# A change to a kernel

A Trainium2 kernel in raw Bass. Each change is traced through the code before it is run; then its result is given, and at the end why.

## The inputs

From the reference program:

~~~python
D_MODEL = 1024
BATCH = 1
SEQ = 1024
DEPTH = 1
DEC_BATCH = 8
DEC_SEQ = 1
PAST_LEN = 8192
PAGE_SIZE = 128
MIX_WIDTH = D_MODEL
A_WIDTH = 3 * MIX_WIDTH // 8
A_HEADS = 4
A_HEAD_DIM = A_WIDTH // A_HEADS
CHUNK = 128
B_WIDTH = 3 * MIX_WIDTH // 8
B_BLOCKS = 8
B_BLOCK_DIM = B_WIDTH // B_BLOCKS
CONV_WIDTH = 4
LRU_C = 8.0
C_WIDTH = MIX_WIDTH - A_WIDTH - B_WIDTH
C_HEADS = 4
C_HEAD_DIM = C_WIDTH // C_HEADS
N_MEM = 256
IN_WIDTH = 3 * A_WIDTH + 2 * B_WIDTH + 2 * C_WIDTH
EPS = 1e-6
kernel_name = "hymba_gmlp_rglru_memxattn_step"
_drawn_inputs = setup_inputs
def setup_inputs(seed: int = 0) -> dict:
    key = jax.random.key(seed)
    ks = jax.random.split(key, 32)
    f32 = jnp.float32
    nrm = lambda k, s, sc: jax.random.normal(k, s, f32) * sc
    a_init = jax.random.uniform(ks[20], (DEPTH, B_WIDTH), f32, 0.9, 0.999)
    return {
        "x_prompt": nrm(ks[0], (BATCH, SEQ, D_MODEL), 1.0),
        "x_sample": nrm(ks[1], (DEC_BATCH, DEC_SEQ, D_MODEL), 1.0),
        "mem_prompt": nrm(ks[2], (BATCH, N_MEM, D_MODEL), 1.0),
        "cache_mem_k": nrm(ks[3], (DEPTH, DEC_BATCH, N_MEM, C_HEADS, C_HEAD_DIM), 1.0),
        "cache_mem_v": nrm(ks[4], (DEPTH, DEC_BATCH, N_MEM, C_HEADS, C_HEAD_DIM), 1.0),
        "state_conv": nrm(ks[5], (DEPTH, DEC_BATCH, CONV_WIDTH - 1, B_WIDTH), 1.0),
        "state_h": nrm(ks[6], (DEPTH, DEC_BATCH, B_WIDTH), 0.5),
        "g_pre": 1.0 + nrm(ks[7], (DEPTH, D_MODEL), 0.02),
        "g_post": 1.0 + nrm(ks[8], (DEPTH, D_MODEL), 0.02),
        "w_in": nrm(ks[9], (DEPTH, D_MODEL, IN_WIDTH), D_MODEL ** -0.5),
        "w_out": nrm(ks[10], (DEPTH, MIX_WIDTH, D_MODEL), MIX_WIDTH ** -0.5),
        "g_v": 1.0 + nrm(ks[11], (DEPTH, A_WIDTH), 0.02),
        "w_s": nrm(ks[12], (DEPTH, A_HEADS, CHUNK, CHUNK), CHUNK ** -0.5),
        "b_s": 1.0 + nrm(ks[13], (DEPTH, A_HEADS, CHUNK), 0.02),
        "w_conv": nrm(ks[14], (DEPTH, CONV_WIDTH, B_WIDTH), CONV_WIDTH ** -0.5),
        "b_conv": nrm(ks[15], (DEPTH, B_WIDTH), 0.01),
        "w_a": nrm(ks[16], (DEPTH, B_BLOCKS, B_BLOCK_DIM, B_BLOCK_DIM), B_BLOCK_DIM ** -0.5),
        "b_a": nrm(ks[17], (DEPTH, B_WIDTH), 0.01),
        "w_x": nrm(ks[18], (DEPTH, B_BLOCKS, B_BLOCK_DIM, B_BLOCK_DIM), B_BLOCK_DIM ** -0.5),
        "b_x": nrm(ks[19], (DEPTH, B_WIDTH), 0.01),
        "lru_lambda": jnp.log(a_init) - jnp.log1p(-a_init),
        "g_mem": 1.0 + nrm(ks[21], (DEPTH, D_MODEL), 0.02),
        "w_mk": nrm(ks[22], (DEPTH, D_MODEL, C_WIDTH), D_MODEL ** -0.5),
        "w_mv": nrm(ks[23], (DEPTH, D_MODEL, C_WIDTH), D_MODEL ** -0.5),
    }
def setup_inputs(seed=0):
    import zlib
    import numpy as np
    out = dict(_drawn_inputs(seed))
    spreads = {}
    factors = {'g_post': 38.735,
     'g_v': 25.641,
     'b_s': 45.084,
     'b_a': 22.797,
     'b_x': 8.0,
     'g_mem': 20.508,
     'cache_mem_k': 3.904,
     'cache_mem_v': 3.118}
    for name, (base, spread) in spreads.items():
        noise = np.random.default_rng([zlib.crc32(name.encode()), seed]).standard_normal(out[name].shape)
        drawn = base * np.exp(spread * noise) if base else spread * noise
        out[name] = __import__('jax').numpy.asarray(drawn.astype(out[name].dtype))
    for name, factor in factors.items():
        out[name] = (out[name] * factor).astype(out[name].dtype)
    return out
~~~

## The kernel

This version passes the check below. Parts that the changes do not touch are left out, as marked.

~~~python
from contextlib import ExitStack
import numpy as np
import concourse.bass as bass
from concourse import mybir
F = mybir.dt.float32
R = mybir.dt.float32r
ALU = mybir.AluOpType
ACT = mybir.ActivationFunctionType
AX = mybir.AxisListType
P = 128
DM = 1024
NT, NS = 1024, 8
TT = NT + NS
KT = DM // P
NG = 3
GN = TT // NG
NCH = NT // P
LASTC = TT - P
WF = 2 * P
NL = 32
EPS = 1e-6
NM, MT = 256, 2
NH, HD = 4, 64
AH, AD = 4, 96
AW = AH * AD
LRU_C = 8.0
T_Q, T_GC, T_XB, T_V, T_GA, T_GB, T_U, N_TILES = 0, 2, 4, 7, 10, 13, 16, 19
ATT0 = 4
PAR = {}
# ... lines 30 to 34 left out
N_PAR = _at
K_ORDER = [3, 4, 5, 6, 7, 0, 1, 2]
MIX_BANKS = (6, 7, 4)
GATE_PAIRS = [(0, 0), (1, 0), (0, 1), (1, 1), (2, 1), (1, 2), (2, 2)]
class Tally:
    def __init__(self, eng, sem):
        self.eng, self.sem, self.base, self.k = eng, sem, 0, 0
    def mark(self, ins):
        ins.then_inc(self.sem, 1)
        self.k += 1
    def wait(self):
        self.eng.wait_ge(self.sem, self.base + self.k)
    def link(self, ins):
        self.mark(ins)
        self.wait()
def build(nc, d):
    with ExitStack() as ctx:
        def sb(name, shape, dt=F):
            return ctx.enter_context(nc.sbuf_tensor(name, shape, dt))
        def sem(name):
            return ctx.enter_context(nc.semaphore(name))
# ... lines 56 to 65 left out
        ident, ones = sb("ident", [P, P]), sb("ones", [P, P])
        eps = sb("eps", [P, 1])
        attn = sb("attn", [P, NM])
        par = sb("par", [P, N_PAR])
        ssq, rstd = sb("ssq", [P, MT]), sb("rstd", [P, MT])
        ssv, rstdv = sb("ssv", [P, 36]), sb("rstdv", [P, 36])
        mx, negm = sb("mx", [P, 4]), sb("negm", [P, 4])
# ... lines 73 to 79 left out
        ps = ctx.enter_context(nc.psum_tensor("ps", [P, 8, 512], F))
        with nc.sbuf_tensor("mixT", [P, KT, TT], F) as mixT, \
             nc.sbuf_tensor("zT", [P, 11, TT], F) as zT, \
             nc.sbuf_tensor("x_ring", [P, 2, TT], F) as x_ring, \
             nc.sbuf_tensor("probsT", [P, TT], F) as probsT:
# ... lines 85 to 89 left out
        def over(name, at, shape):
            nonlocal filled
            if at > filled:
                sb(f"gap_{name}", [P, at - filled])
            filled = at + int(np.prod(shape[1:]))
            return sb(name, shape, R)
# ... lines 96 to 115 left out
        x_s, y_s = zT[0:NL, 8, 0:DM], kv[0:NL, :, :]
        y_out = zf[:, 5 * TT:5 * TT + 2 * DM].rearrange("p (c n) -> p c n", c=2)
        g_post = zf[:, 7 * TT:7 * TT + DM]
        s_r, s_i, s_th = zT[:, 0, :], probs[:, :], probsT[:, :]
        s_a2, s_sig = x_ring[:, 0, :], x_ring[:, 1, :]
# ... lines 121 to 125 left out
        def wo_source(n):
            if n in (0, 1, 7):
                return w_stage[:, n % 7, :]
            return wo_early[:, n - 2, :] if n < 6 else zT[:, 0, 0:DM]
        def pc(name, i=0, n=1):
            return par[:, PAR[name] + i:PAR[name] + i + n]
# ... lines 132 to 144 left out
        const_set, w_masked, wlo_done, qc_done, xsq_done, whi_done, xhi_done = map(sem, (
            "const_set", "w_masked", "wlo_done", "qc_done", "xsq_done", "whi_done", "xhi_done"))
        xlo_done, memg_done, root_done, xsum_done, rstdB_done = map(sem, (
            "xlo_done", "memg_done", "root_done", "xsum_done", "rstdB_done"))
        kvp_done, kv_done, kTp_done, khi_done, klo_done, vhi_done, vlo_done = map(sem, (
            "kvp_done", "kv_done", "kTp_done", "khi_done", "klo_done", "vhi_done", "vlo_done"))
# ... lines 151 to 161 left out
        q_done = sem("q_done")
        y_half, ysq_half, yg_half, y_last, x_free = map(sem, ("y_half", "ysq_half", "yg_half", "y_last", "x_free"))
        (oshi_done, os_done, ys_done, yslo_done, ysum_done, yssq_done, ysroot_done, ys_ready,
         xs_in) = map(sem, (
# ... lines 166 to 184 left out
        def _(sp):
            def load_w(m, slot):
                sp.dma_start(w_stage[:, slot, :], d["w_tiles"][m]).then_inc(w_in[slot], 16)
            def load_cache(n):
                if n >= 6:
                    sp.wait_ge(cache_read, n - 5)
                src = d["kcT"][n] if n < NS else d["vc"][n - NS]
                sp.dma_start(cache_ring[:, n % 6, :], src).then_inc(c_in[n % 6], 16)
# ... lines 193 to 242 left out
            def load_wo(n):
                sp.dma_start(wo_source(n), d["w_out"][K_ORDER[n]]).then_inc(wo_in[n], 16)
# ... lines 245 to 256 left out
            def load_x(c0, slot):
                sp.dma_start(x_ring[:, slot, 0:DM], d["x_all"][bass.ds(c0, P), :]).then_inc(x_in[slot], 16)
# ... lines 259 to 262 left out
            sp.wait_ge(cache_read, 2 * NS)
            sp.dma_start(g_post, d["g_post"].partition_broadcast(P)).then_inc(gpost_in, 16)
            sp.wait_ge(wo_done, 1)
            load_wo(7)
            with sp.Fori(0, 3) as i:
                for v in range(2):
                    u = 1 - v
                    sp.wait_ge(y_ready, i * 2 + (v + 1))
                    sp.dma_start(d["o_y"][bass.ds(i * (2 * P) + v * P, P), :], y_out[:, u, :]).then_inc(y_stored[u], 16)
                    load_x(i * (2 * P) + (2 + v) * P, u)
            sp.wait_ge(ys_ready, 1)
            sp.dma_start(d["o_y"][NT:TT, :], y_s[NL - NS:NL].rearrange("p a b -> p (a b)")).then_inc(ys_stored, 16)
            sp.wait_ge(y_ready, 7)
            sp.dma_start(d["o_y"][6 * P:7 * P, :], y_out[:, 1, :]).then_inc(y_stored[1], 16)
            for n in range(2):
                half = slice(n * 512, (n + 1) * 512)
                sp.wait_ge(y_last, n + 1)
                sp.dma_start(d["o_y"][7 * P:NT, half], y_out[:, 0, half]).then_inc(y_stored[0], 16)
            sp.wait_ge(y_stored[0], 16 * 5)
            sp.wait_ge(y_stored[1], 16 * 4)
# ... lines 283 to 288 left out
        def _(pe):
            def parts(g, slot, k, cols, x, bank):
                wk = slice(k * P, (k + 1) * P)
                for n, (w, xx) in enumerate(((w_hi, x_hi), (w_hi, x_lo), (w_lo, x_hi))):
                    last = pe.matmul(ps[:, bank, 0:GN], w[:, slot, wk], xx[:, k, cols],
                                     start=(x == 0 and n == 0), stop=(x == KT - 1 and n == 2))
                return last
            def gemm(m, g, slot, between=None):
                if g == 0:
                    pe.wait_ge(wlo_done, m + 1)
                pe.wait_ge(z_used, g + 1 if isinstance(m, int) and m == 2 else m * 3 + (g - 2))
                last_use = isinstance(m, int) and m == N_TILES - 1 and g == NG - 1
                for x, k in enumerate(K_ORDER if last_use else range(KT)):
                    last = parts(g, slot, k, slice(g * GN, (g + 1) * GN), x, g)
                    if between and x < KT - 1:
                        between(x)
                    if last_use and x < KT - 1:
                        last.then_inc(x_free, 1)
                last.then_inc(z_done, 1)
            def start_tiles(m, k):
                if m == 0 and k == 0:
                    pe.wait_ge(wfirstlo_done, 1)
                elif (m, k) in ((0, WF // P), (1, 0)):
                    pe.wait_ge(wlo_done, m + 1)
                if m == 0:
                    pe.wait_ge(xlo_done, k + 1)
                for g in range(NG):
                    last = parts(g, m, k, slice(g * GN, (g + 1) * GN), k, 3 * m + g)
                    if k == KT - 1:
                        last.then_inc(z_done, 1)
            for k in range(KT):
                start_tiles(0, k)
                if k in (2, 4, 6):
                    start_tiles(1, k // 2 - 1)
            for k in range(3, KT):
                start_tiles(1, k)
            gemm(2, 0, 0)
            pe.wait_ge(xsum_done, KT - 1)
            pe.wait_ge(const_set, 4)
            pe.wait_ge(z_used, 6)
            for g in range(NG):
                pe.matmul(ps[:, 5 + g, 0:GN], ones[:, :], probs[:, g * GN:(g + 1) * GN],
                          start=True, stop=True).then_inc(rstdp_done, 1)
            gemm(2, 1, 0)
            gemm(2, 2, 0)
            for k in range(KT):
                pe.wait_ge(mlo_done, k // 2 + 1)
                pe.wait_ge(wmlo_done, k // 2 + 1)
                for mt in range(MT):
                    for n, (a, w) in enumerate(((memT_hi, w_mem_hi), (memT_lo, w_mem_hi),
                                                (memT_hi, w_mem_lo))):
                        last = pe.matmul(ps[:, 3 + mt, :], a[:, k, mt * P:(mt + 1) * P], w[:, k, :],
                                         start=(k == 0 and n == 0), stop=(k == KT - 1 and n == 2))
            last.then_inc(kvp_done, 1)
            gemm(3, 0, 1)
            pe.wait_ge(kv_done, 2)
            pe.wait_ge(root_done, 3)
            for t in range(2):
                for mt in range(MT):
                    last = pe.transpose(ps[:, 5, t * NM + mt * P:t * NM + (mt + 1) * P],
                                        kv[:, mt, t * P:(t + 1) * P], ident[:, :])
            last.then_inc(kTp_done, 1)
            gemm(3, 1, 1)
            gemm(3, 2, 1)
            pe.wait_ge(khi_done, 4)
            pe.wait_ge(klo_done, 4)
            pe.wait_ge(vlo_done, 1)
            with pe.Fori(0, 4) as i:
                for u in range(2):
                    m, s = i * 2 + (ATT0 + u), i * 2 + u
                    pe.wait_ge(qc_done, s * 2 + 2)
                    for t in range(2):
                        for hh in range(2):
                            out = ps[:, 3 + hh, t * NM:(t + 1) * NM]
                            pe.matmul(out, q_st[:, u, hh, t, :], k_hh[:, hh, t, :], start=True, stop=False)
                            last = pe.matmul(out, q_st[:, u, hh, t, :], k_ll[:, hh, t, :], start=False, stop=True)
                            if t == 1:
                                last.then_inc(sc_done, 1)
                    gemm(m, 0, u)
                    for b in range(2):
                        pe.wait_ge(p_done, s * 4 + (2 + 2 * b))
                        for n in range(4):
                            last = pe.transpose(ps[:, 5 + b, n * P:(n + 1) * P],
                                                probs[:, (4 * b + n) * P:(4 * b + n + 1) * P], ident[:, :])
                        last.then_inc(pTp_done, 1)
                    gemm(m, 1, u)
                    for h in range(NH):
                        if h % 2 == 0:
                            pe.wait_ge(pTlo_done, s * 2 + (h // 2 + 1))
                        for mt in range(MT):
                            pT = slice((2 * h + mt) * P, (2 * h + mt + 1) * P)
                            pe.matmul(ps[:, 7, h * 2 * HD:(h + 1) * 2 * HD], probsT_hi[:, pT], v_hl[:, mt, h, :],
                                      start=(mt == 0), stop=(mt == 1), skip_group_check=True)
                            last = pe.matmul(ps[:, 7, h * 2 * HD:h * 2 * HD + HD], probsT_lo[:, pT],
                                             v_hl[:, mt, h, 0:HD], start=False, stop=True,
                                             skip_group_check=True)
                    last.then_inc(pv_done, 1)
                    gemm(m, 2, u)
                    pe.wait_ge(attn_done, s + 1)
                    for t in range(2):
                        last = pe.transpose(ps[:, 7, t * P:(t + 1) * P],
                                            attn[:, t * P:(t + 1) * P], ident[:, :])
                    last.then_inc(attnT_done, 1)
            def gates(j, g):
                for gate in range(2):
                    n = (j * 3 + g) * 2 + gate
                    if n >= 3:
                        pe.wait_ge(gate_used, n - 2)
                    pairs = [(x, kin) for x, (kin, out) in enumerate(GATE_PAIRS) if out == j]
                    if n == 8:
                        pe.wait_ge(sp_exp, 1)
                    cols, bank = slice(g * GN, (g + 1) * GN), 3 + n % 3
                    x = GATE_PAIRS.index((j, j))
# ... lines 402 to 409 left out
            def col0(c):
                return min(c * P, LASTC)
# ... lines 412 to 415 left out
            def v_transpose(c):
                if c == 1:
                    pe.wait_ge(c_done, 8)
                if c >= 2:
                    pe.wait_ge(vt_used, c - 1)
                for j in range(3):
                    last = pe.transpose(ps[:, 6 + c % 2, j * P:(j + 1) * P],
                                        zT[:, 5 + j, col0(c):col0(c) + P], ident[:, :])
                last.then_inc(vt_done, 1)
# ... lines 425 to 430 left out
            def sample_scores(n):
                pe.wait_ge(c_in[n % 6], 16 * (n // 6 + 1))
                for mt in range(MT):
                    for t in range(2):
                        last = pe.matmul(ps[:, 5, mt * 32 + n * NH:mt * 32 + (n + 1) * NH],
                                         cache_ring[:, n % 6, t * NM + mt * P:t * NM + (mt + 1) * P],
                                         qb[:, t, n, :], start=(t == 0), stop=(t == 1))
                last.then_inc(cache_read, 1)
            def sample_values(n):
                part = NS + n
                pe.wait_ge(c_in[part % 6], 16 * (part // 6 + 1))
                for t in range(2):
                    at = (t * NS + n) * NH
                    for mt in range(MT):
                        last = pe.matmul(ps[:, 7, at:at + NH],
                                         cache_ring[:, part % 6, mt * NM + t * P:mt * NM + (t + 1) * P],
                                         pT_s[:, mt, n * NH:(n + 1) * NH], start=(mt == 0), stop=(mt == 1))
                last.then_inc(cache_read, 1)
            pe.wait_ge(qb_done, 4)
            for g in range(NG):
                def between(x):
                    if x in (2, 5):
                        sample_scores(3 * g - 1 + x // 3)
# ... lines 454 to 458 left out
            def spatial(c):
                pe.wait_ge(vn_done, c // 4 + 1)
                pe.wait_ge(vt_used if c < 2 else mix_done, 9 if c < 2 else c - 1)
                for h in range(AH):
                    last = pe.matmul(ps[:, 6 + c % 2, h * AD:(h + 1) * AD], wsT[:, h, :],
                                     v_tok[:, c, h * AD:(h + 1) * AD], start=True, stop=True)
                last.then_inc(sp_done, 1)
# ... lines 466 to 508 left out
            def project(c, u, first=False):
                pe.wait_ge(o_done, c + 1)
                for x, k in enumerate(K_ORDER):
                    if first:
                        pe.wait_ge(wo_done, x + 1)
                    for n in range(2):
                        last = product(u, k, n, x)
                last.then_inc(y_done, 1)
            def product(u, k, n, x):
                ok, cols = slice(k * P, (k + 1) * P), slice(n * 512, (n + 1) * 512)
                for part, (o, w) in enumerate(((o_hi, wo_hi), (o_hi, wo_lo), (o_lo, wo_hi))):
                    last = pe.matmul(ps[:, 3 * u + n, :], o[:, u, ok], w[:, k, cols],
                                     start=(x == 0 and part == 0), stop=(x == KT - 1 and part == 2))
                return last
# ... lines 523 to 527 left out
                    cols = slice(n * 512, (n + 1) * 512)
                    pe.matmul(ps[0:2 * NL, 6 + n, :], o_s[:, k, :], wo_hi[:, k, cols],
                              start=(x == 0), stop=(x == KT - 1), skip_group_check=True)
                    last = pe.matmul(ps[0:NL, 6 + n, :], o_s[:, k, 0:NL], wo_lo[:, k, cols],
                                     start=False, stop=(x == KT - 1), skip_group_check=True)
            last.then_inc(ys_done, 1)
            with pe.Fori(0, 3) as i:
                for v in range(2):
                    pe.wait_ge(y_used, i * 2 + (v + 1))
                    project(i * 2 + (v + 1), v)
            pe.wait_ge(y_used, 7)
            pe.wait_ge(o_done, 8)
            for n in range(2):
                for x, k in enumerate(K_ORDER):
                    last = product(0, k, n, x)
                last.then_inc(y_half, 1)
        @block.scalar
        def _(act):
            own = Tally(act, act_own)
            def split_w(m, slot, arrived):
                act.wait_ge(w_in[slot], arrived)
                if not isinstance(m, int) or m >= 2:
                    act.wait_ge(z_done, m * 3 + (-3))
                act.activation(w_hi[:, slot, :], w_stage[:, slot, :], ACT.Copy).then_inc(whi_done, 1)
            def split_tile(m):
                split_w(m, m % 2, 16 * (m // 2 + 1))
            act.wait_ge(lam_done, 1)
            act.activation(lt[:, 1, :], lt[:, 0, :], ACT.Exp, scale=-1.0).then_inc(elam_done, 1)
            act.wait_ge(wfirst_in, 16)
            act.activation(w_hi[:, 0, 0:WF], w_stage[:, 0, 0:WF], ACT.Copy).then_inc(wfirsthi_done, 1)
            act.wait_ge(par_in, 16)
            for k in range(KT):
                if k == 1:
                    act.wait_ge(w_in[0], 16)
                    act.activation(w_hi[:, 0, WF:DM], w_stage[:, 0, WF:DM], ACT.Copy).then_inc(whi_done, 1)
                if k == 2:
                    split_tile(1)
                act.wait_ge(xT_in[k], 16)
                act.activation(x_hi[:, k, :], mixT[:, k, :], ACT.Copy, scale=pc("g_pre", k)).then_inc(xhi_done, 1)
            for k in range(KT):
                act.wait_ge(xlo_done, k + 1)
                act.activation(mixT[:, k, :], mixT[:, k, :], ACT.Square).then_inc(xsq_done, 1)
                if k == 3:
                    split_tile(2)
            act.wait_ge(memn_in, 16)
            for mt in range(MT):
                own.link(act.activation(probsT[:, 0:DM], mem_nat[:, mt, :], ACT.Square, accum_out=ssq[:, mt:mt + 1]))
            act.wait_ge(xsum_done, KT - 1)
            for i in range(4):
                kk = slice(2 * i, 2 * i + 2)
                act.wait_ge(memg_done, i + 1)
                act.activation(memT_hi[:, kk, :], memT[:, kk, :], ACT.Copy).then_inc(mhi_done, 1)
                act.wait_ge(wm_in[i], 16)
                act.activation(w_mem_hi[:, kk, :], w_mem[:, kk, :], ACT.Copy).then_inc(mhi_done, 1)
            split_tile(3)
            act.wait_ge(const_set, 5)
            for g in range(NG):
                act.wait_ge(rstdp_done, g + 1)
                act.activation(rstdB[:, g * GN:(g + 1) * GN], ps[:, 5 + g, 0:GN], ACT.Sqrt, scale=1.0 / DM,
                               bias=eps[:, :]).then_inc(root_done, 1)
            own.wait()
            act.activation(rstd[:, :], ssq[:, :], ACT.Sqrt, scale=1.0 / DM, bias=eps[:, :]).then_inc(root_done, 1)
            split_tile(4)
            act.wait_ge(kvp_done, 1)
            act.wait_ge(rstdB_done, 4)
            for mt in range(MT):
                act.activation(kv[:, mt, :], ps[:, 3 + mt, :], ACT.Copy, scale=rstd[:, mt:mt + 1]).then_inc(kv_done, 1)
            act.wait_ge(kv_done, 2)
            act.activation(v_hl[:, :, :, 0:HD], kv[:, :, 256:512].rearrange("p m (h n) -> p m h n", h=NH),
                           ACT.Copy).then_inc(vhi_done, 1)
            def split_q(c0, slot):
                for hh in range(2):
                    r = slice(hh * HD, (hh + 1) * HD)
                    act.activation(q_st[r, slot, hh, :, :], zT[r, 0:2, bass.ds(c0, P)], ACT.Copy).then_inc(qhi_done, 1)
            act.wait_ge(q_done, 2)
            split_q(0, 0)
            act.wait_ge(z_used, 3 * (T_GC + 1))
            act.activation(sig_c[0], mixT[:, 6, :], ACT.Sigmoid).then_inc(gcsig_done, 1)
            act.wait_ge(kTp_done, 1)
            for src in range(2):
                for hh in range(2):
                    r, to = slice(hh * HD, (hh + 1) * HD), (hh + src) % 2
                    act.activation(k_hh[to * HD:(to + 1) * HD, hh, :, :],
                                   ps[r, 5, :].rearrange("p (t n) -> p t n", t=2), ACT.Copy).then_inc(khi_done, 1)
            act.wait_ge(z_used, 3 * (T_GC + 2))
            act.activation(sig_c[1], mixT[:, 7, :], ACT.Sigmoid).then_inc(gcsig_done, 1)
            def attention(s):
                act.wait_ge(negm_done, s + 1)
                for h in range(NH):
                    t, hh = h // 2, h % 2
                    n = hh * 2 + t
                    act.activation(probs[:, h * NM:(h + 1) * NM], ps[:, 3 + hh, t * NM:(t + 1) * NM],
                                   ACT.Exp, bias=negm[:, n:n + 1], scale=HD ** -0.5,
                                   accum_out=sums[:, h:h + 1]).then_inc(p_done, 1)
                for b in range(2):
                    act.wait_ge(pTp_done, s * 2 + (b + 1))
                    act.activation(probsT_hi[:, b * 512:(b + 1) * 512], ps[:, 5 + b, :],
                                   ACT.Copy).then_inc(pThi_done, 1)
            split_tile(ATT0 + 1)
            attention(0)
            with act.Fori(0, 3) as i:
                for v in range(2):
                    split_q(i * (2 * P) + (v + 1) * P, 1 - v)
                    split_w(i * 2 + (ATT0 + 2 + v), v, i * 16 + 64)
                    attention(i * 2 + (v + 1))
            split_q(7 * P, 1)
            split_tile(12)
            attention(7)
            def gate_sigmoids(j, g):
                for gate, (dst, bias) in enumerate(((s_r, "b_a"), (s_i, "b_x"))):
                    n = (j * 3 + g) * 2 + gate
                    act.wait_ge(gate_done, n + 1)
                    act.activation(dst[:, g * GN:(g + 1) * GN], ps[:, 3 + n % 3, 0:GN], ACT.Sigmoid,
                                   bias=pc(bias, j)).then_inc(gate_used, 1)
            def decay(j):
                act.wait_ge(gate_used, 6 * (j + 1))
                act.wait_ge(placed, 2 * j)
                act.activation(s_th, s_r, ACT.Tanh, scale=nsp[:, j:j + 1]).then_inc(decay_done, 1)
                act.activation(s_a2, s_r, ACT.Exp, scale=lt[:, 5, j:j + 1]).then_inc(decay_done, 1)
                act.wait_ge(decay_done, 3 * j + 2)
                act.activation(s_r, s_r, ACT.Exp, scale=nsp[:, j:j + 1]).then_inc(decay_done, 1)
            def place(j):
                act.wait_ge(scan_done, 2 * (j + 1))
                act.wait_ge(gate_done, 6 * min(j + 2, 3))
                act.wait_ge(ixc_done, j + 1)
                act.activation(mixT[:, 3 + j, :], s_th, ACT.Copy).then_inc(placed, 1)
                act.activation(h_last[:, j, :], s_th[:, NT - 1:TT], ACT.Copy).then_inc(placed, 1)
            def root_b(j):
                act.wait_ge(rest_done, j + 1)
                act.activation(s_th, s_th, ACT.Sqrt, scale=-1.0).then_inc(root_b_done, 1)
            split_tile(13)
            act.wait_ge(pv_done, NCH)
# ... lines 660 to 679 left out
            act.wait_ge(vsum_done, 9)
            act.activation(rstdv[:, :], ssv[:, :], ACT.Sqrt, scale=1.0 / AD, bias=eps[:, :]).then_inc(vroot_done, 1)
            act.wait_ge(ga_done, 3)
            act.wait_ge(nsp_done, 1)
# ... lines 684 to 691 left out
            act.wait_ge(kv_stored, 16)
            act.activation(p_s, ps[0:32, 5, 0:NM], ACT.Exp, bias=sst[:, 1:2], scale=HD ** -0.5,
                           accum_out=sst[:, 2:3]).then_inc(sp_exp, 1)
            gate_sigmoids(1, 1)
# ... lines 696 to 714 left out
            def split_o(c0, slot):
                act.activation(o_hi[:, slot, :].rearrange("p (k n) -> p k n", k=KT),
                               mixT[:, :, bass.ds(c0, P)], ACT.Copy).then_inc(ohi_done, 1)
            def y_stats(c, u):
                act.wait_ge(y_done, c + 1)
                if not isinstance(c, int) or c > 0:
                    act.wait_ge(ysq_done, c)
                act.activation(probs[:, 0:DM].rearrange("p (a b) -> p a b", a=2), ps[:, 3 * u:3 * u + 2, :],
                               ACT.Square, accum_out=sy[:, u:u + 1]).then_inc(ysq_done, 1)
                act.wait_ge(ysq_done, c + 1)
                act.activation(ry[:, u:u + 1], sy[:, u:u + 1], ACT.Sqrt, scale=1.0 / DM,
                               bias=eps[:, :]).then_inc(yroot_done, 1)
            act.wait_ge(z_done, 3 * (N_TILES - 1))
            act.wait_ge(c_done, NCH)
# ... lines 729 to 751 left out
            act.wait_ge(yssq_done, 1)
            act.activation(sy[0:NL, 3:4], sy[0:NL, 2:3], ACT.Sqrt, scale=1.0 / DM,
                           bias=eps[0:NL, :]).then_inc(ysroot_done, 1)
            with act.Fori(0, 3) as i:
                for v in range(2):
# ... lines 757 to 760 left out
            for n in range(2):
                act.wait_ge(y_half, n + 1)
                act.activation(probs[:, n * 512:(n + 1) * 512], ps[:, n, :], ACT.Square,
                               accum_out=sl[:, n:n + 1]).then_inc(ysq_half, 1)
            act.wait_ge(ysq_half, 2)
            act.wait_ge(yms_done, 1)
            act.activation(ry[:, 0:1], sl[:, 1:2], ACT.Sqrt, scale=1.0 / DM, bias=sl[:, 0:1]).then_inc(yroot_done, 1)
        @block.gpsimd
        def _(pool):
            def low_w(m, slot):
                pool.wait_ge(whi_done, m + 1)
                pool.tensor_tensor(w_lo[:, slot, :], w_stage[:, slot, :], w_hi[:, slot, :].bitcast(F),
                                   ALU.subtract).then_inc(wlo_done, 1)
# ... lines 774 to 778 left out
            pool.memset(ones[:, :], 1.0).then_inc(const_set, 1)
            pool.memset(eps[:, :], EPS).then_inc(const_set, 1)
            pool.wait_ge(wlo_done, 2)
            low_w(2, 0)
# ... lines 783 to 804 left out
            def keep_xc(j):
                pool.wait_ge(gate_used, 6 * (j + 1))
                pool.tensor_tensor(s_i, s_i, mixT[:, 3 + j, :], ALU.mult).then_inc(ixc_done, 1)
# ... lines 808 to 824 left out
            def low_o(c0, slot):
                pool.tensor_tensor(o_lo[:, slot, :].rearrange("p (k n) -> p k n", k=KT),
                                   mixT[:, :, bass.ds(c0, P)],
                                   o_hi[:, slot, :].bitcast(F).rearrange("p (k n) -> p k n", k=KT),
                                   ALU.subtract).then_inc(o_done, 1)
            def add_x(c, u, arrived):
                pool.wait_ge(y_used, c + 2)
                pool.wait_ge(x_in[u], arrived)
                pool.tensor_tensor(y_out[:, u, :], y_out[:, u, :], x_ring[:, u, 0:DM], ALU.add).then_inc(y_ready, 1)
            pool.wait_ge(ohi_done, 1)
            low_o(0, 1)
            pool.wait_ge(oshi_done, 1)
            pool.tensor_tensor(o_s[:, :, NL:2 * NL], mixT[:, :, TT - NL:TT], o_s[:, :, 0:NL].bitcast(F),
                               ALU.subtract).then_inc(os_done, 1)
            pool.wait_ge(ohi_done, 2)
            low_o(P, 0)
            add_x(0, 1, 16)
            with pool.Fori(0, 3) as i:
                for v in range(2):
                    pool.wait_ge(ohi_done, i * 2 + (v + 3))
                    low_o(i * (2 * P) + (v + 2) * P, 1 - v)
                    add_x(i * 2 + (v + 1), v, i * 16 + 16 * (1 + v))
        @block.vector
        def _(dve):
            own = Tally(dve, dve_own)
            def evac(m, g, dst):
                dve.wait_ge(z_done, m * 3 + (g + 1))
                dve.tensor_tensor(dst, ps[:, g, 0:GN], rstdB[:, g * GN:(g + 1) * GN], ALU.mult).then_inc(z_used, 1)
            def raw(m, g, dst):
                dve.wait_ge(z_done, m * 3 + (g + 1))
                dve.tensor_copy(dst, ps[:, 3 * m + g, 0:GN]).then_inc(z_used, 1)
            def grp(g):
                return slice(g * GN, (g + 1) * GN)
            dve.wait_ge(par_in, 16)
            own.link(dve.tensor_scalar(lt[:, 2, :], pc("lam", 0, 3), -1.0, None, ALU.mult))
            dve.tensor_tensor(lt[:, 0, :], pc("lam", 0, 3), lt[:, 2, :], ALU.max).then_inc(lam_done, 1)
            def low_w(m, cols):
                return dve.tensor_tensor(w_lo[:, m, cols], w_stage[:, m, cols], w_hi[:, m, cols].bitcast(F),
                                         ALU.subtract)
            dve.wait_ge(wfirsthi_done, 1)
            low_w(0, slice(0, WF)).then_inc(wfirstlo_done, 1)
            for k in range(KT):
                if k in (1, 2):
                    dve.wait_ge(whi_done, k)
                    low_w(k - 1, slice(WF, DM) if k == 1 else slice(0, DM)).then_inc(wlo_done, 1)
                dve.wait_ge(xhi_done, k + 1)
                dve.scalar_tensor_tensor(x_lo[:, k, :], mixT[:, k, :], pc("g_pre", k), x_hi[:, k, :].bitcast(F),
                                         ALU.mult, ALU.subtract).then_inc(xlo_done, 1)
            for k in range(1, KT):
                dve.wait_ge(xsq_done, k + 1)
                dve.tensor_tensor(probs[:, :], mixT[:, 0, :] if k == 1 else probs[:, :], mixT[:, k, :],
                                  ALU.add).then_inc(xsum_done, 1)
                if k == 3:
                    for g in range(NG):
                        raw(0, g, zT[:, 0, grp(g)])
                dve.wait_ge(xsum_done, k)
            for g in range(NG):
                raw(1, g, zT[:, 1, grp(g)])
            for i in range(4):
                kk = slice(2 * i, 2 * i + 2)
                dve.wait_ge(memT_in[i], 16)
                dve.tensor_tensor(memT[:, kk, :], memT[:, kk, :],
                                  pc("g_mem", 2 * i, 2).unsqueeze(2).broadcast_to([P, 2, NM]), ALU.mult).then_inc(memg_done, 1)
                dve.wait_ge(mhi_done, 2 * i + 1)
                dve.tensor_tensor(memT_lo[:, kk, :], memT[:, kk, :], memT_hi[:, kk, :].bitcast(F),
                                  ALU.subtract).then_inc(mlo_done, 1)
            for g in range(NG):
                dve.wait_ge(root_done, g + 1)
                dve.reciprocal(rstdB[:, grp(g)], rstdB[:, grp(g)]).then_inc(rstdB_done, 1)
                dve.wait_ge(rstdB_done, g + 1)
                evac(2, g, mixT[:, 6, grp(g)])
            dve.wait_ge(root_done, 4)
            dve.reciprocal(rstd[:, :], rstd[:, :]).then_inc(rstdB_done, 1)
            for tile in (zT[:, 0, :], zT[:, 1, :]):
                dve.tensor_tensor(tile, tile, rstdB[:, :], ALU.mult).then_inc(q_done, 1)
            dve.wait_ge(elam_done, 1)
            own.link(dve.tensor_scalar(lt[:, 3, :], lt[:, 1, :], 2.0, None, ALU.add))
            own.link(dve.reciprocal(lt[:, 4, :], lt[:, 3, :]))
            own.link(dve.tensor_tensor(lt[:, 3, :], lt[:, 4, :], lt[:, 1, :], ALU.mult))
            own.link(dve.tensor_tensor(lt[:, 4, :], lt[:, 3, :], lt[:, 3, :], ALU.mult))
            own.link(dve.tensor_scalar(lt[:, 5, :], lt[:, 4, :], 1.0 / 17, None, ALU.mult))
            for n in range(15, 2, -2):
                own.link(dve.scalar_tensor_tensor(lt[:, 5, :], lt[:, 5, :], 1.0 / n, lt[:, 4, :], ALU.add, ALU.mult))
            own.link(dve.scalar_tensor_tensor(lt[:, 5, :], lt[:, 5, :], 1.0, lt[:, 3, :], ALU.add, ALU.mult))
            own.link(dve.tensor_scalar(lt[:, 2, :], lt[:, 2, :], 0.0, -LRU_C, ALU.max, ALU.mult))
            own.link(dve.scalar_tensor_tensor(nsp[:, :], lt[:, 5, :], -2.0 * LRU_C, lt[:, 2, :], ALU.mult, ALU.add))
            dve.tensor_scalar(lt[:, 5, :], nsp[:, :], 2.0, None, ALU.mult).then_inc(nsp_done, 1)
            dve.wait_ge(vhi_done, 1)
            dve.tensor_tensor(v_hl[:, :, :, HD:2 * HD], kv[:, :, 256:512].rearrange("p m (h n) -> p m h n", h=NH),
                              v_hl[:, :, :, 0:HD].bitcast(F), ALU.subtract).then_inc(vlo_done, 1)
            dve.wait_ge(khi_done, 4)
            for hh in range(2):
                r = slice(hh * HD, (hh + 1) * HD)
                for to in range(2):
                    dve.tensor_tensor(k_ll[to * HD:(to + 1) * HD, hh, :, :], ps[r, 5, :].rearrange("p (t n) -> p t n", t=2),
                                      k_hh[r, hh, :, :].bitcast(F), ALU.subtract).then_inc(klo_done, 1)
            def gate_c(j):
                dve.wait_ge(gcsig_done, j + 1)
                dve.tensor_tensor(mixT[:, 6 + j, :], mixT[:, 6 + j, :], sig_c[j], ALU.mult)
            gate_c(0)
            for g in range(NG):
                evac(3, g, mixT[:, 7, grp(g)])
            dve.wait_ge(const_set, 3)
            dve.wait_ge(q_done, 2)
            for t in range(2):
                for hh in range(2):
                    r = slice(hh * HD, (hh + 1) * HD)
                    dve.tensor_copy(qb[r, t, :, 2 * t + hh], zT[r, t, NT:TT]).then_inc(qb_done, 1)
            def attend(m, s, c0, dst, between=(None,) * 3):
                for hh in range(2):
                    dve.wait_ge(sc_done, s * 2 + (hh + 1))
                    own.mark(dve.tensor_reduce(mx[:, 2 * hh:2 * hh + 2],
                                               ps[:, 3 + hh, :].rearrange("p (t n) -> p t n", t=2), AX.X, ALU.max))
                own.wait()
                dve.tensor_scalar(negm[:, :], mx[:, :], -HD ** -0.5, None, ALU.mult).then_inc(negm_done, 1)
                if between[0]:
                    between[0]()
                evac(m, 0, dst(0))
                for b in range(2):
                    half = slice(b * 512, (b + 1) * 512)
                    dve.wait_ge(pThi_done, s * 2 + (b + 1))
                    dve.tensor_tensor(probsT_lo[:, half], ps[:, 5 + b, :], probsT_hi[:, half].bitcast(F),
                                      ALU.subtract).then_inc(pTlo_done, 1)
                dve.wait_ge(p_done, s * 4 + 4)
                own.link(dve.reciprocal(rsum[:, :], sums[:, :]))
                if between[1]:
                    between[1]()
                evac(m, 1, dst(1))
                dve.wait_ge(pv_done, s + 1)
# ... lines 954 to 965 left out
            def convolve(j):
                xb, xc = zT[:, 2 + j, :], mixT[:, 3 + j, :]
                def tap(back):
                    w = pc("w_conv", 4 * j + 3 - back)
                    own.mark(dve.scalar_tensor_tensor(xc[:, back:NT], xb[:, 0:NT - back], w, xc[:, back:NT],
                                                      ALU.mult, ALU.add))
                    return dve.scalar_tensor_tensor(xc[:, NT:TT], pc("st_conv", 24 * j + 8 * (3 - back), 8), w,
                                                    xc[:, NT:TT], ALU.mult, ALU.add)
                def first():
                    dve.wait_ge(z_used, 3 * (T_XB + j + 1))
                    own.link(dve.tensor_scalar(xc, xb, pc("w_conv", 4 * j + 3), pc("b_conv", j), ALU.mult, ALU.add))
                    own.mark(tap(1))
                def second():
                    own.wait()
                    own.mark(tap(2))
                def third():
                    own.wait()
                    tap(3).then_inc(conv_done, 1)
                return first, second, third
# ... lines 985 to 996 left out
            def gate_a(j):
                dve.wait_ge(gasig_done, j + 1)
                dve.tensor_tensor(mixT[:, j, :], mixT[:, j, :], (zT[:, 9, :], zT[:, 10, :], s_th)[j],
                                  ALU.mult).then_inc(ga_done, 1)
            def v_sums(c):
                dve.wait_ge(vsq_done, c + 1)
                dve.tensor_reduce(ssv[:, 4 * c:4 * c + 4], v_sq[:, c % 4, :].rearrange("p (h n) -> p h n", h=AH),
                                  AX.X, ALU.add).then_inc(vsum_done, 1)
            def rest(j):
                dve.wait_ge(decay_done, 3 * (j + 1))
                dve.scalar_tensor_tensor(s_th, s_a2, 1.0, s_th, ALU.add, ALU.mult).then_inc(rest_done, 1)
            def scan(j):
                dve.wait_ge(root_b_done, j + 1)
                dve.wait_ge(ixc_done, j + 1)
                own.link(dve.tensor_tensor(s_i, s_i, s_th, ALU.mult))
                dve.tensor_tensor_scan(s_th[:, 0:NT], s_r[:, 0:NT], s_i[:, 0:NT], 0.0, ALU.mult, ALU.add).then_inc(scan_done, 1)
                own.link(dve.tensor_tensor(s_th[:, NT:TT], s_r[:, NT:TT], pc("st_h", 8 * j, 8), ALU.mult))
                dve.tensor_tensor(s_th[:, NT:TT], s_th[:, NT:TT], s_i[:, NT:TT], ALU.add).then_inc(scan_done, 1)
# ... lines 1015 to 1021 left out
            dve.wait_ge(vroot_done, 1)
            own.link(dve.reciprocal(rstdv[:, :], rstdv[:, :]))
            for q, (c0, n) in enumerate(((0, 4), (4, 4), (8, 1))):
                vv = v_tok[:, c0:c0 + n, :].rearrange("p c (h n) -> p (c h) n", h=AH)
# ... lines 1026 to 1032 left out
            for g in range(NG):
# ... lines 1034 to 1038 left out
                if g == 2:
                    dve.wait_ge(sp_exp, 1)
                    own.link(dve.reciprocal(sst[:, 3:4], sst[:, 2:3]))
                    dve.tensor_scalar(p_s, p_s, sst[:, 3:4], None, ALU.mult).then_inc(sp_norm, 1)
                for c in range(3 * g, 3 * g + 3):
# ... lines 1044 to 1065 left out
            def times_u(m, g):
                out = mixT[:, m - T_U, grp(g)]
                dve.wait_ge(z_done, 3 * m + g + 1)
                dve.tensor_tensor(out, ps[:, g, 0:GN], out, ALU.mult).then_inc(z_used, 1)
            dve.wait_ge(a_done, 9)
            def close_b(j):
                dve.wait_ge(placed, 2 * (j + 1))
                dve.wait_ge(gbm_done, j + 1)
                dve.tensor_tensor(mixT[:, 3 + j, :], mixT[:, 3 + j, :], zT[:, 8 + j, :], ALU.mult).then_inc(b_done, 1)
# ... lines 1075 to 1080 left out
            rest(2)
            times_u(17, 1)
            close_b(1)
            times_u(17, 2)
            scan(2)
            close_b(2)
            def low_wo(n):
                k = K_ORDER[n]
                dve.wait_ge(wohi_done, n + 1)
                dve.tensor_tensor(wo_lo[:, k, 0:DM], wo_source(n), wo_hi[:, k, 0:DM].bitcast(F),
                                  ALU.subtract).then_inc(wo_done, 1)
            times_u(18, 0)
            times_u(18, 1)
            low_wo(0)
            low_wo(1)
            times_u(18, 2)
            dve.wait_ge(cache_read, 2 * NS)
            for t in range(2):
                for hh in range(2):
                    r = slice(hh * HD, (hh + 1) * HD)
                    got = ps[r, 7, t * 32:(t + 1) * 32].rearrange("p (n h) -> p n h", h=NH)[:, :, 2 * t + hh]
                    dve.tensor_tensor(mixT[r, 6 + t, NT:TT], got, mixT[r, 6 + t, NT:TT],
                                      ALU.mult).then_inc(cs_done if t + hh < 2 else y_used, 1)
            for n in range(2, KT):
                low_wo(n)
            dve.wait_ge(gpost_in, 16)
            def finish(c, u, stored):
                dve.wait_ge(yroot_done, c + 1)
                own.link(dve.reciprocal(ry[:, u:u + 1], ry[:, u:u + 1]))
                if stored is not None:
                    dve.wait_ge(y_stored[u], stored)
                dve.scalar_tensor_tensor(y_out[:, u, :].rearrange("p (a b) -> p a b", a=2), ps[:, 3 * u:3 * u + 2, :],
                                         ry[:, u:u + 1], g_post.rearrange("p (a b) -> p a b", a=2),
                                         ALU.mult, ALU.mult).then_inc(y_used, 1)
            finish(0, 1, None)
            dve.wait_ge(yslo_done, 1)
            dve.tensor_tensor(y_s, ps[0:NL, 6:8, :], probsT[0:NL, 0:DM].rearrange("p (a b) -> p a b", a=2),
                              ALU.add).then_inc(ysum_done, 1)
            dve.wait_ge(ysroot_done, 1)
            own.link(dve.reciprocal(sy[0:NL, 3:4], sy[0:NL, 3:4]))
            own.link(dve.scalar_tensor_tensor(y_s, y_s, sy[0:NL, 3:4], g_post[0:NL].rearrange("p (a b) -> p a b", a=2),
                                              ALU.mult, ALU.mult))
            dve.wait_ge(xs_in, 16)
            dve.tensor_tensor(y_s, y_s, x_s.rearrange("p (a b) -> p a b", a=2), ALU.add).then_inc(ys_ready, 1)
            finish(1, 0, None)
            finish(2, 1, 16)
            base = own.base + own.k
            with dve.Fori(0, 2) as i:
                for v in range(2):
                    own.base, own.k = i * 2 + (base + v), 0
                    finish(i * 2 + (3 + v), v, i * 16 + (16 + 16 * v))
            own.base, own.k = base + 4, 0
            dve.wait_ge(y_stored[0], 16 * 3)
            dve.wait_ge(x_in[0], 16 * 4)
            halves = [slice(n * 512, (n + 1) * 512) for n in range(2)]
            for n in range(2):
                dve.wait_ge(ysq_half, n + 1)
                if n == 0:
                    dve.tensor_scalar(sl[:, 0:1], sl[:, 0:1], 1.0 / DM, EPS, ALU.mult, ALU.add).then_inc(yms_done, 1)
                dve.tensor_tensor(y_out[:, 0, halves[n]], ps[:, n, :], g_post[:, halves[n]], ALU.mult).then_inc(yg_half, 1)
            dve.wait_ge(yroot_done, 8)
            own.link(dve.reciprocal(ry[:, 0:1], ry[:, 0:1]))
            dve.wait_ge(yg_half, 2)
            for n in range(2):
                dve.scalar_tensor_tensor(y_out[:, 0, halves[n]], y_out[:, 0, halves[n]], ry[:, 0:1],
                                         x_ring[:, 0, halves[n]], ALU.mult, ALU.add).then_inc(y_last, 1)
_OUTS = {"o_y": [TT, DM], "o_kv": [P, MT, 512], "o_conv": [P, 3, 3 + NS], "o_st": [P, 72],
         "o_h": [P, 3, 1 + NS], "o_vs": [NS, AW]}
def kernel(**inputs):
    import concourse.bacc as bacc
    from concourse.bass_utils import run_bass_kernel_spmd
    a = {k: np.asarray(v) for k, v in inputs.items()}
    def tiles(w):
        return w.reshape(-1, P, w.shape[-1]).transpose(1, 0, 2)
    def per_part(v):
        return v.reshape(-1, P).T
    x_all = np.concatenate([a["x_prompt"][0], a["x_sample"][:, 0]], axis=0)
    w_in = a["w_in"][0]
    cuts = {"u": 0, "v": AW, "ga": 2 * AW, "xb": 3 * AW, "gb": 4 * AW, "q": 5 * AW, "gc": 5 * AW + 256}
    order = [("q", 2), ("gc", 2), ("xb", 3), ("v", 3), ("ga", 3), ("gb", 3), ("u", 3)]
    cols = np.concatenate([w_in[:, cuts[n]:cuts[n] + P * t] for n, t in order], axis=1)
    w_tiles = cols.reshape(KT, P, N_TILES, P).transpose(2, 1, 0, 3).reshape(N_TILES, P, DM)
    st = a["state_conv"][0].transpose(2, 1, 0).reshape(3, P, 3, NS).transpose(1, 0, 2, 3).reshape(P, 72)
    sh = a["state_h"][0].T.reshape(3, P, NS).transpose(1, 0, 2).reshape(P, 24)
    wc = a["w_conv"][0].T.reshape(3, P, 4).transpose(1, 0, 2).reshape(P, 12)
    par = np.concatenate([per_part(a["g_pre"][0]), per_part(a["g_mem"][0]), wc, per_part(a["b_conv"][0]),
                          per_part(a["b_a"][0]), per_part(a["b_x"][0]), per_part(a["lru_lambda"][0]),
                          st, sh, a["b_s"][0].T], axis=1)
    gate_w = np.zeros((P, 2, len(GATE_PAIRS), P), np.float32)
    for n, name in enumerate(("w_a", "w_x")):
        full = np.zeros((AW, AW), np.float32)
        for b in range(8):
            full[48 * b:48 * b + 48, 48 * b:48 * b + 48] = a[name][0, b]
        for x, (kin, out) in enumerate(GATE_PAIRS):
            gate_w[:, n, x] = full[kin * P:(kin + 1) * P, out * P:(out + 1) * P]
    arrays = {
        "par": par,
        "memT": tiles(a["mem_prompt"][0].T),
        "w_mem": tiles(np.concatenate([a["w_mk"][0], a["w_mv"][0]], axis=1)),
        "w_tiles": w_tiles,
        "xT": tiles(x_all.T),
        "mem_nat": tiles(a["mem_prompt"][0]),
        "x_all": x_all,
        "rows": np.concatenate([a["g_v"][0], a["w_s"][0, :, 0, 0], a["b_s"][0, :, 0]]),
        "wsT": a["w_s"][0].transpose(2, 0, 1),
        "gate_w": gate_w,
        "kcT": a["cache_mem_k"][0].reshape(NS, NM, 2, P).transpose(0, 3, 2, 1).reshape(NS, P, 512),
        "vc": a["cache_mem_v"][0].reshape(NS, MT, P, 256).transpose(0, 2, 1, 3).reshape(NS, P, 512),
        "w_out": a["w_out"][0].reshape(KT, P, DM),
        "g_post": a["g_post"][0],
    }
    nc = bacc.Bacc("TRN2", target_bir_lowering=False, num_devices=1)
    d, feed = {}, {}
    for name, v in arrays.items():
        v = np.ascontiguousarray(v)
        feed["in_" + name] = v
        d[name] = nc.dram_tensor("in_" + name, list(v.shape), F, kind="ExternalInput").ap()
    for name, shape in _OUTS.items():
        d[name] = nc.dram_tensor(name, shape, F, kind="ExternalOutput").ap()
# ... lines 1200 to 1211 left out
~~~

## The check

Each version is built for the chip and then run in the instruction-level simulator with its race detector on. The run must end, and the outputs must be finite and agree with the reference within bounds. A version can fail by a data race, a semaphore race, a deadlock, NaN or inf, wrong values, a read of memory that it has not written, or a refusal by the build. The simulator fills memory that was never written with NaN and refuses most reads of bytes that still belong to an earlier tile. The race detector takes semaphore waits and drains, with what follows from them, as order. Queue order serves between TensorE's matmuls and transposes, except in the row-tile case below; on another engine it does not order a compute instruction's write after an earlier compute instruction's read, whatever the distance. It also counts as data races, when nothing orders them, two engines on one PSUM bank and 32-partition quadrant, reads included; two matmuls from different row tiles of one tiling mode into one bank and quadrant; and two Pool instructions in which different Q7 cores both read or both write the same 16 partitions, the cores being counted from each operand's start partition. A wait on an engine's compute instruction covers its earlier compute instructions. Most reads of SBUF or PSUM bytes last written under another tensor's name are refused, padding included.

## Change 1, to the kernel above

~~~diff
--- before.py
+++ after.py
@@ -1134,10 +1134,11 @@
             dve.wait_ge(x_in[0], 16 * 4)
             halves = [slice(n * 512, (n + 1) * 512) for n in range(2)]
             for n in range(2):
-                dve.wait_ge(ysq_half, n + 1)
+                dve.wait_ge(y_half, n + 1)
+                dve.tensor_tensor(y_out[:, 0, halves[n]], ps[:, n, :], g_post[:, halves[n]], ALU.mult).then_inc(yg_half, 1)
                 if n == 0:
+                    dve.wait_ge(ysq_half, 1)
                     dve.tensor_scalar(sl[:, 0:1], sl[:, 0:1], 1.0 / DM, EPS, ALU.mult, ALU.add).then_inc(yms_done, 1)
-                dve.tensor_tensor(y_out[:, 0, halves[n]], ps[:, n, :], g_post[:, halves[n]], ALU.mult).then_inc(yg_half, 1)
             dve.wait_ge(yroot_done, 8)
             own.link(dve.reciprocal(ry[:, 0:1], ry[:, 0:1]))
             dve.wait_ge(yg_half, 2)
~~~

### Trace

1. The diff has one hunk, in the vector engine's tail loop `for n in range(2)`.
   - The wait at the loop top changes from `ysq_half, n + 1` to `y_half, n + 1`.
   - The `tensor_tensor` moves ahead of the `n == 0` block. It reads PSUM `ps[:, n, :]` and `g_post`, writes `y_out[:, 0, halves[n]]` and increments `yg_half`.
   - Inside the `n == 0` block a new `dve.wait_ge(ysq_half, 1)` precedes the `tensor_scalar` on `sl[:, 0:1]`.
   - Shapes, increments and tensors are unchanged. The buffers involved are PSUM banks 0 and 1, `y_out` slot 0, `g_post` and `sl`.

2. Who fills the banks? PE ends with `product(0, k, n, x)`, which writes `ps[:, 3 * u + n, :]` with u = 0, so bank 0 for n = 0 and bank 1 for n = 1. `ps` is `[P, 8, 512]` in fp32, so each second index is one 2 KiB bank. After the eight k steps of half n comes `last.then_inc(y_half, 1)`. Thus `y_half` is 1 when bank 0 is complete and 2 when bank 1 is complete. The moved read therefore sees finished sums, and the PE write against the DVE read is closed by `dve.wait_ge(y_half, n + 1)`.

3. Does PE writing bank 1 meet DVE reading bank 0? These are different banks, so the n = 0 read may overlap the n = 1 matmuls safely.

4. Who else reads those banks? The scalar tail runs `act.wait_ge(y_half, n + 1)` and then `act.activation(probs[:, n * 512:(n + 1) * 512], ps[:, n, :], ACT.Square, accum_out=sl[:, n:n + 1]).then_inc(ysq_half, 1)`. It reads bank n on all 128 partitions, hence all four quadrants.

5. Are the two readers ordered for n = 0? ACT starts its Square when `y_half` reaches 1. In the old code DVE waited for `ysq_half` 1, which that Square increments, so the DVE read came after it. In the new code DVE waits for `y_half` 1 and then reads bank 0 over the same partitions. Its `ysq_half, 1` wait now stands after the `tensor_tensor`, so it cannot hold that read back. In the other direction, ACT waits for nothing that the DVE `tensor_tensor` increments before its Square: `yms_done` is awaited only after both Squares, and `yg_half` is awaited only by DVE. One PE increment releases both engines, and neither side follows the other.

6. Is read against read harmless? The Trainium skill's PSUM page says that any two different engines on one bank and 32-partition quadrant at the same time raise the collision error, reads against reads included, and that colliding readers mostly get wrong data. The check states the same as a data race. So the pair in step 5 is a conflict on bank 0.

7. Trip n = 1: DVE has passed `ysq_half` 1 and issued its `tensor_scalar`, then waits for `y_half` 2. ACT's second Square also waits for `y_half` 2. DVE's earlier wait covers only ACT's first Square, so both read bank 1 unordered. The conflict repeats there.

8. Could other DVE waits before the loop impose order? `y_stored[0]` at 48 and `x_in[0]` at 64 concern DMAs of earlier chunks. Neither depends on the ACT Squares of chunk 7, which start from `y_half`.

9. Remaining places.
   - `sl[:, 0:1]`: the in-place `tensor_scalar` follows `ysq_half` 1, so ACT's accumulator output has landed.
   - Deadlock: ACT's Square for n = 0 needs only PE. DVE's wait for `ysq_half` 1 is then met, `yms_done` follows, ACT takes `ysq_half` 2 and `yms_done` 1, then the Sqrt raises `yroot_done`. DVE's `yroot_done` 8 is reachable, with no cycle.
   - `y_out` slot 0: `y_stored[0]` at 48 precedes the loop, covering the earlier stores from that slot. `dve.wait_ge(yg_half, 2)` still precedes the closing in-place operation.
   - Operand legality: the same instruction with one PSUM input and one SBUF input, only moved.

10. Lines 757 to 760 inside ACT's loop are left out, but they stand before the printed tail and cannot order the chunk 7 Squares against DVE reads issued later on `y_half`. The finding that leads is the unordered ACT and DVE access to bank 0, then bank 1, present on every schedule because no semaphore links the pair. Values and progress look sound otherwise. The forecast is that the race detector reports a PSUM bank conflict.

Verdict before the run: it fails with a data race (chance of passing: 3 in 100).

### Result

The version failed with a data race.

~~~text
PsumBankConflict: PSUM bank conflict (core 0): Activation READ(ps) and the earlier DVE READ(ps) both use PSUM bank 0, partitions 0-31, and nothing orders them: the earlier instruction is DVE instruction #310 and engine Activation is only synchronized with DVE instructions through #307.
Prior Instruction I-3335 : DVE TensorTensor wait:S[y_half]>=1 out=[dt.float32@zT_set+5160:[[11352, 128], [1, 512]]] in=[dt.float32@ps_set:[[4096, 128], [1, 512]], dt.float32@zT_set+7224:[[11352, 128], [1, 512]]] op=AluOpType.mult  update:S[yg_half]++1
Current Instruction I-2461 : ACT Activation wait:S[y_half]>=1 out=[dt.float32@probs_set:[[1032, 128], [1, 512]], dt.float32@sl_set:[[2, 128], [1, 1]]] in=[dt.float32@ps_set:[[4096, 128], [1, 512]], 0, 1, 0] func=ActivationFunctionType.Square  update:S[ysq_half]++1
~~~

## Trying a fix

Step 5 found it, and step 7 its repeat on bank 1. DVE's TensorTensor and ACT's Square both wait only for `y_half>=1`; Activation is synchronized through DVE #307, not #310. Making ACT wait for `yg_half` orders the pair and keeps the product first.

~~~diff
--- before.py
+++ after.py
@@ -760,5 +760,5 @@
                     y_stats(i * 2 + (v + 1), v)
             for n in range(2):
-                act.wait_ge(y_half, n + 1)
+                act.wait_ge(yg_half, n + 1)
                 act.activation(probs[:, n * 512:(n + 1) * 512], ps[:, n, :], ACT.Square,
                                accum_out=sl[:, n:n + 1]).then_inc(ysq_half, 1)
~~~

Each Square now follows the product on its bank, and `yg_half` carries PE's `y_half` with it. DVE raises `yg_half` 1 before it waits for `ysq_half` 1, so no cycle arises. The second `yg_half` increment comes after that wait, hence after ACT's first wait. The main new risk is that ACT also inherits DVE's waits for `y_stored[0]` and `x_in[0]`, both fed by earlier chunks. Left-out lines leave a little doubt. Chance of passing: 94 in 100.

The patched version passed the check.

The run confirms that waiting on `yg_half` orders both pairs of reads; it was not run on a chip. The patch cures the fault and keeps the early product. The two reads of a bank stay serial, as before the change but in the other order: each Square now follows DVE's product and its DMA waits. The forecast's "both fed by earlier chunks" is false for `x_in[0]`: 64 counts chunk 7's own load, issued after `y_ready` 6. Its "left-out lines" carried no argument.

## Why change 1 failed

The deciding rule is in the check and in the PSUM page of the Trainium skill: two engines on one PSUM bank and quadrant, reads included, need an order. Before the change `dve.wait_ge(ysq_half, n + 1)` supplied it. A chip would be harmed whenever the two reads overlap: the page reports a `PSUM_COLLISION` error and mostly wrong data for colliding readers. The shared release makes overlap likely (not run on a chip).

The trace in hindsight. The forecast of the trace was right, and steps 5 and 6 decided it. One clause of step 8 is false: `x_in[0]` at 64 is not a load for an earlier chunk. The `load_x` calls of the SP loop put chunks 3, 5 and 7 into slot 0, and `add_x` takes chunks 1, 3 and 5 at 16, 32 and 48, so 64 is chunk 7's own x. The step's conclusion stands, since that load does not depend on ACT's Squares of chunk 7.

The failing result answers the question in step 8: no earlier DVE wait ordered the pair. The repeat on bank 1 in step 7 was not shown by a run of its own, since the message stops at bank 0; the patched version orders both banks. The lines left out in ACT's loop carried no weight, as step 10 says, because they come before the printed tail.

To carry over. When a PSUM read is moved to wait on the producer's semaphore instead of another reader's, check whether that other engine reads the same bank and quadrant on the same release: two readers still need an order.
